# A change to a kernel

A Trainium2 kernel in Tile for eight cores. Each change is traced through the code before it is run; then its result is given, and at the end why.

## The inputs

From the reference program:

~~~python
D_MODEL = 1024
BATCH = 1
SEQ = 512
DEPTH = 2
GRID_W = 64
CTX_LEN = 256
D_FF = ((8 * D_MODEL // 3 + 255) // 256) * 256
HALF_STEP = 0.5
N_MOD = 9
RMS_EPS = 1e-6
NEG_INF = -1e30
CONV_CH = D_MODEL // 4
CONV_K = 3
POOL_CH = D_MODEL // 4
POOL_WINDOWS = (2, 4, 8, 16)
POOL_GROUP = POOL_CH // 4
NA_HEAD_DIM = 64
NA_CH = D_MODEL // 2
NA_HEADS = NA_CH // NA_HEAD_DIM
NA_KH_MAX = 8
NA_KW = 16
NA_QC = 16
NA_KB = NA_QC + NA_KW - 1
D_MIX = CONV_CH + POOL_CH + NA_CH
OFF_B = CONV_CH
OFF_C = 2 * CONV_CH
OFF_P = 3 * CONV_CH
OFF_Q = 3 * CONV_CH + POOL_CH
OFF_K = OFF_Q + NA_CH
OFF_V = OFF_K + NA_CH
D_IN = OFF_V + NA_CH
kernel_name = 'hybrid_conv_pool_neighbourhood_macaron_dit'
_drawn_inputs = setup_float32
def setup_float32(seed: int = 0) -> dict:
    key = jax.random.key(0)
    ks = jax.random.split(key, 16)
    f32 = jnp.float32
    nrm = lambda k, shape, s: jax.random.normal(k, shape, f32) * s
    return {
        'x': nrm(ks[0], (BATCH, SEQ, D_MODEL), 1.0),
        'c': nrm(ks[1], (BATCH, D_MODEL), 1.0),
        'ctx': nrm(ks[2], (BATCH, CTX_LEN, D_MODEL), 1.0),
        'c_ctx': nrm(ks[3], (D_MODEL,), 1.0),
        'w_mod': nrm(ks[4], (DEPTH, D_MODEL, N_MOD * D_MODEL), 0.5 * D_MODEL ** -0.5),
        'b_mod': nrm(ks[5], (DEPTH, N_MOD * D_MODEL), 0.01),
        'norm_g': 1.0 + nrm(ks[6], (DEPTH, 3, D_MODEL), 0.02),
        'ffn_w_in': nrm(ks[7], (DEPTH, 2, D_MODEL, 2 * D_FF), D_MODEL ** -0.5),
        'ffn_w_out': nrm(ks[8], (DEPTH, 2, D_FF, D_MODEL), D_FF ** -0.5),
        'w_in': nrm(ks[9], (DEPTH, D_MODEL, D_IN), D_MODEL ** -0.5),
        'conv_w': nrm(ks[10], (DEPTH, CONV_K, CONV_CH), CONV_K ** -0.5),
        'pool_w': nrm(ks[11], (DEPTH, len(POOL_WINDOWS), POOL_GROUP, POOL_GROUP), POOL_GROUP ** -0.5),
        'pool_scale': 1.0 + nrm(ks[12], (DEPTH, POOL_CH), 0.1),
        'rpb': nrm(ks[13], (DEPTH, NA_HEADS, 2 * NA_KH_MAX - 1, 2 * NA_KW - 1), 0.1),
        'w_out': nrm(ks[14], (DEPTH, D_MIX, D_MODEL), D_MIX ** -0.5),
        'final_g': 1.0 + nrm(ks[15], (D_MODEL,), 0.02),
    }
def setup_float32(seed=0):
    import zlib
    import numpy as np
    out = dict(_drawn_inputs(seed))
    spreads = {}
    factors = {'b_mod': 3.664, 'norm_g': 4.777, 'pool_scale': 10.053, 'rpb': 55.624, 'final_g': 8.216}
    for name, (base, spread) in spreads.items():
        noise = np.random.default_rng([zlib.crc32(name.encode()), seed]).standard_normal(out[name].shape)
        drawn = base * np.exp(spread * noise) if base else spread * noise
        out[name] = __import__('jax').numpy.asarray(drawn.astype(out[name].dtype))
    for name, factor in factors.items():
        out[name] = (out[name] * factor).astype(out[name].dtype)
    return out
def setup_inputs():
    return {k: jnp.asarray(v).astype(jnp.bfloat16) for k, v in setup_float32(0).items()}
~~~

## The kernel

This version passes the check below. Parts that the changes do not touch are left out, as marked.

~~~python
import ml_dtypes
import numpy as np
import concourse.bass as bass
from concourse import mybir
BF = mybir.dt.bfloat16
F32 = mybir.dt.float32
I32 = mybir.dt.int32
ACT = mybir.ActivationFunctionType
ALU = mybir.AluOpType
AXL = mybir.AxisListType
R8 = ("core_a", "core_b", "hbm")
D = 1024
FF = 352
KT = ((0, 128), (128, 128), (256, 96))
EPS = 1e-6
NEG = -1e30
MAGIC = 0x5F3759DF
BLOCKS = ((0, 1), (0, 1, 2), (1, 2, 3), (2, 3))
OFF_Q, OFF_K, OFF_V = 1024, 1536, 2048
GROUPS = [list(range(8))]
def input_shard_spec():
    return {
        "x": (None, R8, None),
        "ctx": (None, R8, None),
        "ffn_w_out": (None, None, R8, None),
        "conv_w": (None, None, R8),
        "rpb": (None, R8, None, None),
        "pool_w": (None, ("core_a", "core_b"), "hbm", None),
        "pool_scale": (None, ("core_a", "core_b")),
    }
def pool_matrix(n, w):
    t = np.arange(n)
    left = w // 2
    lo = np.clip(t - left, 0, n)
    hi = np.clip(t + w - left, 0, n)
    tp = t[:, None]
    m = ((tp >= lo) & (tp < hi)) / (hi - lo)[None, :]
    return m - np.eye(n)
# ... lines 39 to 66 left out
    eps = np.full((128, 32), EPS * D / 64 - hi)
# ... lines 68 to 70 left out
class Kernel:
    def __init__(self, tc, ins, outs):
        self.tc, self.nc, self.ins, self.out = tc, tc.nc, ins, outs[0]
        self.sem_next = 0
    def send(self, dst, src, **pattern):
        cc = self.cc
        sem = cc.sems[self.sem_next]
        self.sem_next += 1
        inc = cc.remote_dma_broadcast_einops(dst[:], src[:], remote_sem=sem, **pattern)
        cc.wait_inc(sem, inc, acquire=[dst[:]])
    def no_dep(self, later, earlier):
        for a in later:
            for b in earlier:
                self.tc.declare_no_dep(a.ins, b.ins, reason="disjoint parts of one tile")
    def gather(self, dst, src):
        self.send(dst, src, repeat="R p f -> S p R f")
    def alltoall(self, dst, src):
        self.send(dst, src, rearrange="R p S f -> S p R f")
    def load(self, out, in_, eng=None, after=None):
        d = (eng or self.nc.sync).dma_start(out=out, in_=in_)
        if after is not None:
            self.tc.add_manual_dep(
                d.ins, after.ins.name,
                mybir.DependencyInfo(mybir.DependencyClass.Sync, mybir.DependencyReason.DATA),
                reason="paced load")
        return d
    def plan(self, key, cost, out, in_):
        self.queue.append((key, cost, out, in_))
    def pop(self, budget):
        self.credit = min(self.credit + budget, 2.4) if budget else 0.0
        while self.queue and self.credit >= self.queue[0][1] - 0.3:
            self.credit -= self.pop1()
    def pop1(self):
        key, cost, out, in_ = self.queue.pop(0)
        self.load(out, in_, after=self.mark)
        return cost
    def need(self, key):
        while any(q[0] == key for q in self.queue):
            self.pop1()
    def modulation(self, wm, ntile, bias, land, name):
        nc = self.nc
        ps = self.pss.tile([128, 16, 2], F32, name="ps_mod", tag="S")
        for t in range(ntile):
            for j in range(8):
                nc.tensor.matmul(
                    ps[:, t, :], lhsT=wm[:, j, t * 128 : (t + 1) * 128], rhs=self.sc[:, j],
                    start=(j == 0), stop=(j == 7),
                )
        mine = self.res.tile([128, ntile * 2], F32, name=f"mod_{name}")
        self.mark = nc.vector.tensor_tensor(
            mine[:].rearrange("p (t v) -> p t v", v=2), ps[:, :ntile, :],
            bias[:].unsqueeze(2).to_broadcast([128, ntile, 2]), ALU.add,
        )
        self.gather(land, mine)
    v3 = staticmethod(lambda ap: ap.rearrange("p (m t) -> p m t", t=32))
    @staticmethod
    def per_m(ap):
        return ap.unsqueeze(2).to_broadcast([128, 8, 32])
    def square(self, s):
        sq = self.tmp.tile([128, 256], BF, name="sq")
        self.nc.scalar.activation(sq[:], self.x[s][:], ACT.Square)
        self.sq[s] = sq
    def mean_square(self, ss, s):
        nc, sq = self.nc, self.sq[s]
        nc.tensor.matmul(ss, lhsT=self.ones, rhs=self.eps, start=True, stop=False)
        for m in range(8):
            nc.tensor.matmul(ss, lhsT=self.ones, rhs=sq[:, m * 32 : (m + 1) * 32], start=False, stop=(m == 7))
    def rsqrt(self, ss, n, mid=None):
        nc = self.nc
        y = self.tmp.tile([128, 96], F32, name="rs0")
        nc.vector.tensor_scalar(y[:, :n].bitcast(I32), ss.bitcast(I32), -0.5, float(MAGIC), ALU.mult, ALU.add)
        if mid:
            mid()
        for it in range(2):
            a = self.tmp.tile([128, 96], F32, name="rsa")
            nc.vector.scalar_tensor_tensor(a[:, :n], y[:, :n], -0.5, y[:, :n], ALU.mult, ALU.mult)
            b = self.tmp.tile([128, 96], F32, name="rsb")
            nc.vector.tensor_tensor(b[:, :n], a[:, :n], ss, ALU.mult)
            y2 = self.tmp.tile([128, 96], F32, name=f"rs{it + 1}")
            nc.vector.scalar_tensor_tensor(y2[:, :n], b[:, :n], 1.5, y[:, :n], ALU.add, ALU.mult)
            y = y2
        return y
    def rstd(self, s, mid=None):
        ss = self.pss.tile([128, 32], F32, name="ps_ss", tag="S")
        self.mean_square(ss[:], s)
        return self.rsqrt(ss[:], 32, mid)[:, :32].unsqueeze(1).to_broadcast([128, 8, 32])
    def b1(self, s, part=3):
        nc, land, x = self.nc, self.yland[s], self.x[s]
        if part & 1:
            t1 = self.tmp.tile([128, 4, 256], BF, name="t1")
            nc.vector.tensor_tensor(t1[:], land[:, 0:4, :], land[:, 4:8, :], ALU.add)
            t2 = self.t2 = self.tmp.tile([128, 2, 256], BF, name="t2")
            nc.vector.tensor_tensor(t2[:], t1[:, 0:2, :], t1[:, 2:4, :], ALU.add)
        if part & 2:
            t2 = self.t2
            t3 = self.tmp.tile([128, 256], F32, name="t3", bufs=1)
            nc.vector.tensor_tensor(t3[:], t2[:, 0, :], t2[:, 1, :], ALU.add)
            nc.vector.tensor_tensor(x[:], x[:], t3[:], ALU.add)
    def b1_pe(self, s):
        nc, land, x = self.nc, self.yland[s], self.x[s]
        ps = self.psy.tile([128, 256], F32, name="ps_sum", tag="Y")
        for r in range(8):
            nc.tensor.matmul(ps[:], lhsT=self.ident, rhs=land[:, r, :], start=(r == 0), stop=(r == 7))
        nc.vector.tensor_tensor(x[:], x[:], ps[:], ALU.add)
        self.square(s)
    def b2(self, s, l, n, eng=None, mid=None):
        nc, x, v3 = self.nc, self.x[s], self.v3
        xs = self.tmp.tile([128, 256], F32, name="xs")
        (eng or nc.gpsimd).tensor_tensor(v3(xs[:]), v3(x[:]), self.per_m(self.G[l, n, s]), ALU.mult)
        rb = self.rstd(s, mid)
        hs = self.tmp.tile([128, 256], F32, name="hs")
        nc.vector.tensor_tensor(v3(hs[:]), v3(xs[:]), rb, ALU.mult)
        h = self.tmp.tile([128, 256], BF, name=f"h{s}")
        nc.vector.tensor_tensor(v3(h[:]), v3(hs[:]), self.per_m(self.shift[l, n, s]), ALU.add)
        self.gather(self.hland[s], h)
    def b2_ss(self, s):
        ss = self.pss.tile([128, 32], F32, name="ps_ss", tag="S")
        self.mean_square(ss[:], s)
        ms = self.ms[s] = self.tmp.tile([128, 32], F32, name="ms")
        self.nc.vector.tensor_copy(ms[:], ss[:])
    def pool_norm(self, s, g):
        x, v3, pool = self.x[s], self.v3, self.nc.gpsimd
        ms = self.ms[s]
        new = lambda name: self.tmp.tile([128, 32], F32, name=name, bufs=1)
        xs = self.tmp.tile([128, 256], F32, name="xs")
        pool.tensor_tensor(v3(xs[:]), v3(x[:]), self.per_m(g), ALU.mult)
        y = new("pr0")
        pool.tensor_scalar(y[:].bitcast(I32), ms[:].bitcast(I32), -0.5, float(MAGIC), ALU.mult, ALU.add)
        for it in range(2):
            a, b, c, y2 = new("pra"), new("prb"), new("prc"), new(f"pr{it + 1}")
            pool.tensor_tensor(a[:], y[:], y[:], ALU.mult)
            pool.tensor_tensor(b[:], a[:], ms[:], ALU.mult)
            pool.tensor_scalar(c[:], b[:], -0.5, 1.5, ALU.mult, ALU.add)
            pool.tensor_tensor(y2[:], c[:], y[:], ALU.mult)
            y = y2
        return xs, y[:].unsqueeze(1).to_broadcast([128, 8, 32])
    def b2_pool(self, s, l, n, pre=None):
        v3, pool = self.v3, self.nc.gpsimd
        xs, rb = pre or self.pool_norm(s, self.G[l, n, s])
        hs = self.tmp.tile([128, 256], F32, name="hs")
        pool.tensor_tensor(v3(hs[:]), v3(xs[:]), rb, ALU.mult)
        h = self.tmp.tile([128, 256], BF, name=f"h{s}")
        pool.tensor_tensor(v3(h[:]), v3(hs[:]), self.per_m(self.shift[l, n, s]), ALU.add)
        self.gather(self.hland[s], h)
    def y_store(self, y, ps, mp, i, gate, eng):
        eng = bool(eng)
        dst = y[:].rearrange("p S (m t) -> p m S t", t=32)[:, 2 * mp + i]
        src = ps[:, i, :].rearrange("p (S t) -> p S t", t=32)
        sc = gate[:, 2 * mp + i : 2 * mp + i + 1]
        if eng:
            self.mark = self.nc.vector.tensor_scalar(dst, src, sc, None, ALU.mult)
        else:
            self.mark = self.nc.scalar.activation(dst, src, ACT.Copy, scale=sc)
        for other, mp2, e in self.stored:
            if mp2 != mp and e != eng:
                self.no_dep([self.mark], [other])
        self.stored.append((self.mark, mp, eng))
        return self.mark
    def ffn(self, s, l, n, vec=(), loads=(1.1, 1.1, 1.1, 1.1)):
        nc = self.nc
        w1, w2 = self.w1[l, n], self.w2[l, n]
        gate = self.gate[l, 2 * n, s]
        land = self.hland[s][:].rearrange("p R (m t) -> p R m t", t=32)
        g = self.gpool.tile([128, 3, 256], BF, name="g")
        for kt, (o, sz) in enumerate(KT):
            ps = self.psa.tile([128, 2, 256], F32, name="ps_ab", tag="A")
            for half in range(2):
                for m in range(8):
                    c0 = half * FF + o
                    nc.tensor.matmul(ps[:sz, half, :], lhsT=w1[:, m, c0 : c0 + sz], rhs=land[:, :, m, :], start=(m == 0), stop=(m == 7))
            th = self.tmp.tile([128, 256], F32, name="th")
            self.mark = nc.scalar.activation(th[:sz, :], ps[:sz, 0, :], ACT.Tanh, scale=0.5)
            u = self.tmp.tile([128, 256], F32, name="u")
            nc.vector.scalar_tensor_tensor(u[:sz, :], th[:sz, :], 1.0, ps[:sz, 0, :], ALU.add, ALU.mult)
            nc.vector.tensor_tensor(g[:sz, kt, :], u[:sz, :], ps[:sz, 1, :], ALU.mult)
            self.pop(loads[kt])
            yield
        def mm(ps, i, m, kt):
            sz = KT[kt][1]
            return nc.tensor.matmul(ps[:, i, :], lhsT=w2[:sz, kt, m * 128 : (m + 1) * 128], rhs=g[:sz, kt, :],
                             start=(i == 0 and kt == 0), stop=(i == 1 and kt == 2))
        y = self.ypool.tile([128, 8, 256], BF, name=f"y{s}", tag="y", bufs=2)
        late = self.pss.tile([128, 4, 256], F32, name="ps_y2", tag="S")
        pss = [self.psy.tile([128, 2, 256], F32, name="ps_y", tag="Y")[:] for _ in range(2)] + [late[:, 0:2], late[:, 2:4]]
        for mp in range(3):
            for i in range(2):
                for kt in range(2):
                    mm(pss[mp], i, 2 * mp + i, kt)
        yield
        for mp in range(4):
            mms = [mm(pss[mp], i, 2 * mp + i, kt) for i in range(2) for kt in ((2,) if mp < 3 else range(3))]
            if mp == 3:
                self.no_dep(mms, stores)
            stores = [self.y_store(y, pss[mp], mp, i, gate, 2 * mp + i in vec) for i in range(2)]
            if mp == 1:
                yield
        self.stored.clear()
        self.alltoall(self.yland[s], y)
        self.pop(loads[3])
        yield
    def token_major(self, s, engs):
        land = self.hland[s][:].rearrange("p R (m t) -> p R m t", t=32)
        hb = self.gpool.tile([128, 8, 2, 128], BF, name="hb", bufs=2)
        for b in range(2):
            src = land[:, 4 * b : 4 * b + 4] if s == 2 else land[:, :, :, 16 * b : 16 * b + 16]
            engs[b].tensor_copy(hb[:, :, b, :].rearrange("p m (r c) -> p r m c", c=32 if s == 2 else 16), src)
        return hb
    def p_hb(self, s, engs):
        self.hb[s] = self.token_major(s, engs)
    def p_qk(self, s, l, kv_only=False):
        nc = self.nc
        w = self.win[l]
        land = self.hland[s][:].rearrange("p R (m t) -> p R m t", t=32)
        ps = self.psa.tile([128, 2, 256], F32, name="ps_in", tag="A")
        for m in range(8):
            nc.tensor.matmul(ps[:, 0, :], lhsT=w[:, m, 0:128], rhs=land[:, :, m, :], start=(m == 0), stop=(m == 7))
        kcopy = lambda: nc.vector.tensor_copy(self.k[s][0:64, :], ps[64:128, 0, :])
        if s != 0:
            kcopy()
        if not kv_only:
            if s == 2:
                nc.scalar.activation(self.q[s][0:64, :], ps[0:64, 0, :], ACT.Copy, scale=0.125)
            else:
                nc.scalar.activation(
                    self.q[s][0:64, :].rearrange("p (b r c) -> p r b c", b=2, c=16),
                    ps[0:64, 0, :].rearrange("p (r b c) -> p r b c", b=2, c=16), ACT.Copy, scale=0.125)
        return kcopy
    def p_gates(self, s, l):
        nc = self.nc
        w = self.win[l]
        land = self.hland[s][:].rearrange("p R (m t) -> p R m t", t=32)
        ps = self.psa.tile([128, 2, 256], F32, name="ps_in", tag="A")
        for m in range(8):
            nc.tensor.matmul(ps[:96, 1, :], lhsT=w[:, m, 128:224], rhs=land[:, :, m, :], start=(m == 0), stop=(m == 7))
        cs = self.tmp.tile([32, 256], F32, name="cs")
        nc.scalar.activation(cs[:], ps[64:96, 1, :], ACT.Copy)
        if s == 2:
            bt, ut = self.bC[:], self.uC[:, 1:257]
        else:
            bt = self.bX[:].rearrange("p (r c) -> p r c", c=64)[:, :, 32 * s : 32 * s + 32]
            ut = self.uX[:, 1:513].rearrange("p (r c) -> p r c", c=64)[:, :, 32 * s : 32 * s + 32]
        v = (lambda ap: ap) if s == 2 else (lambda ap: ap.rearrange("p (r c) -> p r c", c=32))
        nc.scalar.activation(bt, v(ps[32:64, 1, :]), ACT.Copy)
        ucopy = lambda: nc.vector.tensor_tensor(ut, v(ps[0:32, 1, :]), v(cs[:]), ALU.mult)
        if s != 0:
            ucopy()
        return ucopy
    def p_vals(self, s, l):
        nc, hb, w = self.nc, self.hb.pop(s), self.win[l]
        pv = self.psy.tile([128, 2, 96], F32, name="ps_vp", tag="Y")
        for b in range(2):
            for m in range(8):
                nc.tensor.matmul(pv[:, b, :], lhsT=hb[:, m, b, :], rhs=w[:, m, 224:320], start=(m == 0), stop=(m == 7))
        self.mark = nc.scalar.activation(self.vp[s][:], pv[:], ACT.Copy)
        self.pop(1.5)
    def conv(self, l, u, b, n, dst):
        nc = self.nc
        ps = self.psy.tile([128, 512], F32, name="ps_cv", tag="Y")
        for t in range(3):
            nc.tensor.matmul(ps[:32, :n], lhsT=self.cdiag[l][:, t * 32 : (t + 1) * 32], rhs=u[:, t : t + n], start=(t == 0), stop=(t == 2))
        for o, v in dst:
            nc.vector.tensor_tensor(o, v(ps[:32, :n]), v(b[:]), ALU.mult)
    def conv_x(self, l):
        nat = lambda s: (lambda ap: ap.rearrange("p (r c) -> p r c", c=64)[:, :, 32 * s : 32 * s + 32])
        self.conv(l, self.uX, self.bX, 512, [
            (self.mix[s][96:128, :].rearrange("p (r c) -> p r c", c=32), nat(s)) for s in range(2)])
    def soft_a(self, S, L):
        nc = self.nc
        mx = self.tmp.tile([128, 1], F32, name="mx")
        nc.vector.tensor_reduce(mx[:], S[:, :L], AXL.X, ALU.max, negate=True)
        p = self.tmp.tile([128, 640], BF, name="p")
        sm = self.tmp.tile([128, 1], F32, name="sm")
        nc.scalar.activation(p[:, :L], S[:, :L], ACT.Exp, bias=mx[:], accum_out=sm[:])
        return p, sm, L
    def soft_b(self, st):
        nc = self.nc
        p, sm, L = st
        ri = self.tmp.tile([128, 1], F32, name="ri")
        nc.vector.reciprocal(ri[:], sm[:])
        pn = self.tmp.tile([128, 640], BF, name="pn")
        nc.vector.tensor_scalar(pn[:, :L], p[:, :L], ri[:], None, ALU.mult)
        return pn
    def transpose_p(self, pn, nt, whole=False):
        nc = self.nc
        tp = self.psa.tile([128, 5, 128], BF, name="ps_t", tag="A")
        for i in range(nt):
            nc.tensor.transpose(tp[:, i, :], pn[:, i * 128 : (i + 1) * 128], self.ident)
        pt = self.tmp.tile([128, 5, 128], BF, name="pt")
        h = nt if whole else nt // 2
        nc.scalar.activation(pt[:, :h, :], tp[:, :h, :], ACT.Copy)
        if h < nt:
            nc.vector.tensor_copy(pt[:, h:nt, :], tp[:, h:nt, :])
        return pt
    def values(self, out_ps, pt, values):
        for i, v in enumerate(values):
            self.nc.tensor.matmul(out_ps, lhsT=v, rhs=pt[:, i, :], start=(i == 0), stop=(i == len(values) - 1))
    def c_scores(self):
        S = self.pss.tile([128, 2, 512], F32, name="ps_S", tag="S")
        for b in range(2):
            self.nc.tensor.matmul(S[:, b, 0:256], lhsT=self.q[2][:, b * 128 : (b + 1) * 128], rhs=self.k[2][:], start=True, stop=True)
        return [(S[:, b, :], 256) for b in range(2)]
    def c_transposes(self, st):
        nc = self.nc
        tp = self.psa.tile([128, 4, 128], BF, name="ps_t", tag="A")
        for b in range(2):
            for i in range(2):
                nc.tensor.transpose(tp[:, 2 * b + i, :], st[b][:, i * 128 : (i + 1) * 128], self.ident)
        pt = self.tmp.tile([128, 5, 128], BF, name="pt")
        nc.scalar.activation(pt[:, :4, :], tp[:], ACT.Copy)
        return [pt[:, 0:2, :], pt[:, 2:4, :]]
    def c_mix(self, pts):
        nc, mix = self.nc, self.mix[2]
        pp = self.psy.tile([128, 256], F32, name="ps_pool", tag="Y")
        for b in range(2):
            nc.tensor.matmul(pp[:96, :], lhsT=self.vp[2][:, b, :], rhs=self.ptab[:, 2048 + b * 256 : 2048 + (b + 1) * 256], start=(b == 0), stop=(b == 1))
        nc.scalar.activation(mix[64:96, :], pp[64:96, :], ACT.Copy)
        ops = self.psy.tile([128, 2, 128], F32, name="ps_o", tag="Y")
        for b in range(2):
            self.values(ops[:96, b, :], pts[b], [self.vp[2][:, i, :] for i in range(2)])
        nc.scalar.activation(mix[0:64, :], ops[0:64, :, :].rearrange("p b q -> p (b q)"), ACT.Copy)
    def mix_out(self, s, l, vec=True):
        nc, gate = self.nc, self.gate[l, 1, s]
        y = self.ypool.tile([128, 8, 256], BF, name=f"y{s}", tag="y", bufs=2)
        if s == 1:
            late = self.pss.tile([128, 4, 256], F32, name="ps_y2", tag="S")
        for mp in range(4):
            if s == 1 and mp > 1:
                ps = late[:, 2 * mp - 4 : 2 * mp - 2]
            else:
                pool, tag = ((self.psy, "Y"), (self.psa, "A"))[mp % 2 if s != 1 else 0]
                ps = pool.tile([128, 2, 256], F32, name="ps_yo", tag=tag)[:]
# ... lines 402 to 411 left out
    def x_scores(self, l, j):
# ... lines 413 to 415 left out
        L = 128 * len(blocks)
        S = self.pss.tile([128, 2, 512], F32, name="ps_S", tag="S")
# ... lines 418 to 435 left out
    def x_tr(self, j, pn):
        return self.transpose_p(pn, len(BLOCKS[j]) + 2, j == 3)
    def x_values(self, j, pt):
        blocks = BLOCKS[j]
        sj, bj = divmod(j, 2)
        vals = [self.vp[b // 2][:, b % 2, :] for b in blocks] + [self.vp[2][:, i, :] for i in range(2)]
        self.pop(1.0)
        ops = self.psy.tile([128, 128], F32, name="ps_o", tag="Y")
        self.values(ops[:96, :], pt, vals)
        mv = self.mix[sj][0:64, :].rearrange("p (r c) -> p r c", c=32)[:, :, 16 * bj : 16 * bj + 16]
        self.nc.scalar.activation(mv, ops[0:64, :].rearrange("p (r c) -> p r c", c=16), ACT.Copy)
    def x_pool(self, s):
        nc = self.nc
        pp = self.psy.tile([128, 256], F32, name="ps_pool", tag="Y")
        for b in range(4):
            nc.tensor.matmul(pp[:96, :], lhsT=self.vp[b // 2][:, b % 2, :], rhs=self.ptab[:, b * 512 + s * 256 : b * 512 + (s + 1) * 256], start=(b == 0), stop=(b == 3))
        nc.scalar.activation(self.mix[s][64:96, :], pp[64:96, :], ACT.Copy)
    def load_ffn(self, l, n):
        ins, res, pid = self.ins, self.res, self.pid
        key = f"ffn{l}{n}"
        w1 = self.w1[l, n] = res.tile([128, 8, 2 * FF], BF, name=f"w1_{l}{n}", tag="wmB" if (l, n) == (1, 1) else f"w1_{l}{n}")
        w2 = self.w2[l, n] = res.tile([128, 3, D], BF, name=f"w2_{l}{n}")
        src = ins["ffn_w_in"][l, n].rearrange("(m p) f -> p m f", p=128)
        for half in range(2):
# ... lines 460 to 465 left out
    def load_win(self, l):
        ins, pid = self.ins, self.pid
        w = self.win[l] = self.res.tile([128, 8, 320], BF, name=f"win{l}")
        src = ins["w_in"][l].rearrange("(m p) f -> p m f", p=128)
        for c0, n, o in ((0, 64, OFF_Q), (64, 64, OFF_K), (128, 32, 0), (160, 32, 256), (192, 32, 512), (224, 64, OFF_V), (288, 32, 768)):
            self.plan(f"win{l}", n / 90, w[:, :, c0 : c0 + n], src[:, :, bass.ds(pid * n + o, n)])
    def load_mixer(self, l):
        nc, ins, res, pid = self.nc, self.ins, self.res, self.pid
        key = f"mix{l}"
        wo = self.wo[l] = res.tile([128, D], BF, name=f"wo{l}")
        pw = res.tile([64, 32], BF, name=f"pw{l}")
        wp = res.tile([64, D], BF, name=f"wp{l}", tag="wp")
        psc = res.tile([64, 1], BF, name=f"psc{l}")
        cwb = res.tile([32, 3], BF, name=f"cwb{l}")
        cd = self.cdiag[l] = res.tile([32, 96], BF, name=f"cdiag{l}")
# ... lines 481 to 486 left out
        def fold():
            self.need(key)
            for t in range(3):
                nc.vector.tensor_tensor(cd[:, t * 32 : (t + 1) * 32], self.ident[0:32, 0:32], cwb[:, t : t + 1].to_broadcast([32, 32]), ALU.mult)
            psf = res.tile([64, 1], F32, name=f"pscf{l}")
            nc.scalar.activation(psf[:], psc[:], ACT.Copy)
            ps = res.tile([64, 32], BF, name=f"pws{l}")
            nc.scalar.activation(ps[:], pw[:], ACT.Copy, scale=psf[:])
            self.pws[l] = ps
        def fold1():
            ps = self.pws[l]
            pp = self.pss.tile([128, 2, 512], F32, name="ps_wp", tag="S")
            for hf in range(2):
                nc.tensor.matmul(pp[0:32, hf, :], lhsT=ps[:], rhs=wp[:, hf * 512 : (hf + 1) * 512], start=True, stop=True)
            nc.scalar.activation(wo[64:96, :], pp[0:32].rearrange("p h f -> p (h f)"), ACT.Copy)
        self.fold[l], self.fold[l, 1] = fold, fold1
    def load_bias(self, l):
        nc, res = self.nc, self.res
        key = f"bias{l}"
        raw = res.tile([128, 8, 48], BF, name=f"rawb{l}", tag="rawb")
        toe = nc.dram_tensor(f"rpb_toe{l}", [16, 15 * 48], BF)
# ... lines 508 to 510 left out
        bias = self.bias[l] = res.tile([128, 1280], BF, name=f"bias{l}", tag="late" if l else "bias0")
        def build():
            self.need(key)
            n = 0
            for j, blocks in enumerate(BLOCKS):
                for b in blocks:
                    nc.vector.tensor_tensor(
                        bias[:, n * 128 : (n + 1) * 128].rearrange("p (i k) -> p i k", k=16),
                        raw[:, :, 16 * (b - j + 1) : 16 * (b - j + 2)],
                        self.mask[:, n, :].unsqueeze(1).to_broadcast([128, 8, 16]), ALU.add)
                    n += 1
        self.build_bias[l] = build
    def run(self):
        tc = self.tc
        engines = {mybir.EngineType.PE, mybir.EngineType.Activation, mybir.EngineType.DVE, mybir.EngineType.SP, mybir.EngineType.Pool}
        with (
            tc.sbuf_pool(name="res", bufs=1) as self.res,
            tc.sbuf_pool(name="tmp", bufs=2) as self.tmp,
            tc.sbuf_pool(name="gp", bufs=2) as self.gpool,
            tc.sbuf_pool(name="yp", bufs=1) as self.ypool,
            tc.psum_pool(name="psa", bufs=2) as self.psa,
            tc.psum_pool(name="psy", bufs=2) as self.psy,
            tc.psum_pool(name="pss", bufs=2) as self.pss,
            tc.manual_schedule(engines=engines),
        ):
            self.body()
    def load_wmod(self, i):
        l, base, n = self.spans[i]
        ins, pid, res = self.ins, self.pid, self.res
        wm = res.tile([128, 8, n * 128], BF, name=f"wm{i}", tag="wmA" if i == 0 else "wmB")
        src = ins["w_mod"][l].rearrange("(p j) f -> p j f", j=8)
        step = 4 if i == 0 else 2
        for j in range(0, 8, step):
            self.plan(f"wm{i}", 0.1 * n * step, wm[:, j : j + step, :], src[:, j : j + step, bass.ds(pid * (n * 128) + base, n * 128)])
        bm = res.tile([128, n], BF, name=f"bm{i}")
        self.plan(f"wm{i}", 0.2, bm[:], ins["b_mod"][l, bass.ds(pid * (n * 128) + base, n * 128)].rearrange("(t p) -> p t", p=128))
        self.wms.append((wm, bm))
    def use_mod(self, i):
# ... lines 549 to 551 left out
        for a, n in enumerate({0: [0], 1: [1, 2], 2: [0, 1, 2]}[i]):
            b = 24 * a
            g1 = res.tile([128, 2, 8], F32, name=f"G{l}{n}")
            ga = res.tile([128, 2, 8], F32, name=f"ga{l}{n}")
            for vec in (1, 0):
                nc.vector.scalar_tensor_tensor(g1[:, vec, :], v[:, b + 8 : b + 16, vec], 1.0, self.ng[:, 3 * l + n, :], ALU.add, ALU.mult)
            for vec in (1, 0):
                nc.vector.tensor_scalar(ga[:, vec, :], v[:, b + 16 : b + 24, vec], 1.0 if n == 1 else 0.25, None, ALU.mult)
            for s in range(3):
                self.G[l, n, s] = g1[:, s // 2, :]
                self.shift[l, n, s] = v[:, b : b + 8, s // 2]
                self.gate[l, n, s] = ga[:, s // 2, :]
    @staticmethod
    def weave(gen, acts=None):
        for i, _ in enumerate(gen, 1):
            for a in (acts or {}).get(i, ()):
                a()
    def body(self):
# ... lines 570 to 572 left out
        ptab_d = nc.inline_tensor(ptab)
        self.w1, self.w2, self.win, self.wo, self.cdiag, self.bias, self.pws = {}, {}, {}, {}, {}, {}, {}
        self.G, self.shift, self.gate, self.sq, self.fold, self.build_bias = {}, {}, {}, {}, {}, {}
        self.stored, self.credit, self.queue, self.mark, self.wms, self.ms, self.hb = [], 0.0, [], None, [], {}, {}
        self.spans = ((0, 0, 3), (0, 3072, 6), (1, 0, 9))
        pid = self.pid = nc.sync.partition_id()
        self.grp = pid // 2
        hland = self.hland = [res.tile([128, 8, 256], BF, name=f"hland{s}") for s in range(3)]
        yland = self.yland = [res.tile([128, 8, 256], BF, name=f"yland{s}") for s in range(3)]
        mland = self.mland = [res.tile([128, 8, 2 * n], F32, name=f"mland{n}") for n in (3, 6, 9)]
        fland = [yland[2], hland[2]]
        cc = res.tile([128, 2, 8], BF, name="cc")
        self.load(cc[:, 0, :], ins["c"][0].rearrange("(p j) -> p j", j=8), nc.scalar)
        self.load(cc[:, 1, :], ins["c_ctx"].rearrange("(p j) -> p j", j=8), nc.scalar)
        xin = res.tile([64, D], BF, name="xin", tag="wp")
        ctxin = res.tile([32, D], BF, name="ctxin", tag="rawb")
        cst = self.cst = res.tile([128, 576], BF, name="cst")
        gin = res.tile([56, 128], BF, name="gin")
# ... lines 591 to 599 left out
        self.pop(1.0)
        self.ident, self.ones, self.eps, self.anti = cst[:, 0:128], cst[:, 128:256], cst[:, 256:288], cst[:, 288:416]
        self.mask = cst[:, 416:576].rearrange("p (n k) -> p n k", k=16)
        self.q = [res.tile([128, 256], BF, name=f"q{s}") for s in range(3)]
        self.k = [res.tile([128, 256], BF, name=f"k{s}") for s in range(3)]
        self.vp = [res.tile([128, 2, 96], BF, name=f"vp{s}") for s in range(3)]
        self.mix = [res.tile([128, 256], BF, name=f"mix{s}") for s in range(3)]
        self.uX = res.tile([32, 514], BF, name="uX")
        self.uC = res.tile([32, 258], BF, name="uC")
        self.bX = res.tile([32, 512], F32, name="bX")
        self.bC = res.tile([32, 256], F32, name="bC")
        zp = res.tile([1, 128], BF, name="zp")
# ... lines 612 to 617 left out
        th = res.tile([128, 16], F32, name="cth")
        ccf = cc[:].rearrange("p v j -> p (v j)")
        nc.scalar.activation(th[:], ccf, ACT.Tanh, scale=0.5)
        sc2 = res.tile([128, 16], F32, name="sc2")
        nc.vector.scalar_tensor_tensor(sc2[:], th[:], 1.0, ccf, ALU.add, ALU.mult)
        sc = res.tile([128, 2, 8], BF, name="sc")
        nc.vector.tensor_scalar(sc[:].rearrange("p v j -> p (v j)"), sc2[:], 0.5, None, ALU.mult)
        self.sc = sc[:].rearrange("p v j -> p j v")
        self.x = [res.tile([128, 256], F32, name=f"x{s}") for s in range(3)]
        v3 = self.v3
        tp = self.psa.tile([128, 8, 32], BF, name="ps_x", tag="A")
        for m in range(8):
            nc.tensor.transpose(tp[:, m, :], ctxin[:, m * 128 : (m + 1) * 128], self.ident[0:32, 0:32])
        nc.vector.tensor_copy(v3(self.x[2][:]), tp[:])
        self.square(2)
        tp = self.psa.tile([128, 8, 64], BF, name="ps_x", tag="A")
        for m in range(8):
            nc.tensor.transpose(tp[:, m, :], xin[:, m * 128 : (m + 1) * 128], self.ident[0:64, 0:64])
        for s in range(2):
            nc.scalar.activation(v3(self.x[s][:]), tp[:, :, s * 32 : (s + 1) * 32], ACT.Copy)
            self.square(s)
        ssc = self.pss.tile([128, 32], F32, name="ps_ss", tag="S")
        self.mean_square(ssc[:], 2)
        ngf = res.tile([128, 7, 8], F32, name="ngf")
        self.ng = ngf[:]
        xr3 = res.tile([128, 3, 256], F32, name="xr3", tag="late")
        xr = [xr3[:, s, :] for s in range(3)]
        with tc.collective(
            replica_groups=GROUPS,
            shared_outs=[t[:] for t in (*hland, *yland, *mland)],
            sems=38,
        ) as self.cc:
            wms, weave, ffn, b1, b2 = self.wms, self.weave, self.ffn, self.b1, self.b2
            def with_mod():
                self.modulation(wms[0][0], 3, wms[0][1], mland[0], "a")
                gt = self.psa.tile([128, 56], BF, name="ps_g", tag="A")
                nc.tensor.transpose(gt[:], gin[:], self.ident[0:56, 0:56])
                nc.vector.tensor_copy(ngf[:].rearrange("p n m -> p (n m)"), gt[:])
            rs = self.rsqrt(ssc[:], 32, with_mod)
            ssx = self.pss.tile([128, 64], F32, name="ps_ssx", tag="S")
            for s in range(2):
                self.mean_square(ssx[:, 32 * s : 32 * s + 32], s)
            nc.vector.tensor_tensor(v3(xr[2]), v3(self.x[2][:]), rs[:, :32].unsqueeze(1).to_broadcast([128, 8, 32]), ALU.mult)
            self.pop(2.0)
            self.load_wmod(1)
            rpb_pad = nc.dram_tensor("rpb_pad", [1, 1088], BF)
# ... lines 664 to 670 left out
            self.ptab = res.tile([128, 2560], BF, name="ptab")
# ... lines 672 to 676 left out
            for s in (2, 0, 1):
                if s == 0:
                    rs = self.rsqrt(ssx[:], 64)
                    for i in range(2):
                        nc.vector.tensor_tensor(v3(xr[i]), v3(self.x[i][:]), rs[:, 32 * i : 32 * i + 32].unsqueeze(1).to_broadcast([128, 8, 32]), ALU.mult)
                hs = self.tmp.tile([128, 256], F32, name="hs")
                nc.vector.tensor_tensor(v3(hs[:]), v3(xr[s]), self.per_m(self.G[0, 0, s]), ALU.mult)
                h = self.tmp.tile([128, 256], BF, name=f"h{s}")
                self.mark = nc.vector.tensor_tensor(v3(h[:]), v3(hs[:]), self.per_m(self.shift[0, 0, s]), ALU.add)
                self.gather(hland[s], h)
                if s == 2:
                    self.pop(1.0)
            self.need("ffn00")
            def mod(i, name):
                self.need(f"wm{i}")
                self.modulation(wms[i][0], self.spans[i][2], wms[i][1], mland[i], name)
            A = lambda f, *a: (lambda: f(*a))
            def slack(s, l, n, extra=()):
                e = dict(extra)
                return {
                    1: e.get(1, ()),
                    2: [A(b1, s, 1), *e.get(2, ())],
                    3: [*e.get(3, ()), A(b1, s, 2), A(self.square, s)],
                    4: e.get(4, ()),
                    5: e.get(5, ()),
                    6: [A(self.b2_ss, s), *e.get(6, ()), A(self.b2_pool, s, l, n)],
                }
# ... lines 704 to 736 left out
            self.mix_out(2, 0)
            s3 = self.mixer_x(0, s0, None, A(pe, 2), A(self.b2_pool_all, 2, 0, 2))
            s3 = self.soft_b(s3)
            self.need("ffn01")
            weave(ffn(2, 0, 1), {
                1: [A(pe, 0), lambda: self.x_values(3, self.x_tr(3, s3)), A(b2, 0, 0, 2)],
                2: [A(self.mix_out, 1, 0)], 6: [A(b1, 1), A(sq, 1)]})
            weave(ffn(0, 0, 1), slack(2, 1, 0, {1: [A(self.b2_ss, 1), A(self.b2_pool, 1, 0, 2)], 2: [A(mod, 2, "c")], 6: [A(self.use_mod, 2)]}))
            self.load_ffn(1, 1)
            self.need("ffn10")
            weave(ffn(1, 0, 1), slack(0, 1, 0))
            weave(ffn(2, 1, 0), slack(1, 1, 0, {1: [fold[1]], 3: [fold[1, 1]]}))
            weave(ffn(0, 1, 0), slack(2, 1, 1, {5: [bias[1]]}))
            weave(ffn(1, 1, 0, (2, 3, 6, 7), (1.1, 1.1, 0.0, 0.0)), {2: [A(b1, 0)], 3: [A(sq, 0)], 4: [A(self.b2_early, 0, 1, 1)], 6: [A(self.b2_late, 0, 1, 1)]})
            qk(2, 1, True)
            self.p_hb(2, (nc.vector, nc.vector))
            vals(2, 1)
            pe(1)
            self.warm(3)
            b2(1, 1, 1, None, hb0)
            k0 = qk(0, 1)
            u0 = gates(0, 1)
# ... lines 759 to 764 left out
            self.warm(3)
            s3 = self.mixer_x(1, s0, None, lambda: None, lambda: None)
            pe(0)
            s3 = self.soft_b(s3)
            self.warm(3)
            b2(0, 1, 2)
            self.x_values(3, self.x_tr(3, s3))
            self.mix_out(1, 1)
            self.warm(3)
            self.need("ffn11")
            weave(ffn(0, 1, 1), {1: [A(b1, 1)], 2: [A(sq, 1)], 3: [A(b2, 1, 1, 2)]})
            weave(ffn(1, 1, 1, (2, 3, 6, 7)), {2: [A(b1, 0, 1)], 3: [A(b1, 0, 2), A(sq, 0)]})
            self.final_pool(0)
            b1(1)
            sq(1)
            self.final(1)
        ov = self.out[0].rearrange("(r s t) (a f) -> s a t r f", r=8, s=2, a=4)
        for s in range(2):
            for a in range(4):
                (nc.sync, nc.scalar)[a % 2].dma_start(out=ov[s, a], in_=fland[s][32 * a : 32 * a + 32, :, :])
    def warm(self, n):
        ps = self.psa.tile([128, 512], F32, name="ps_w", tag="A")
        for _ in range(n):
            self.nc.tensor.matmul(ps[:], lhsT=self.ones, rhs=self.cst[:, 0:512], start=True, stop=True)
    def hbc(self):
        self.hb[2] = self.token_major(2, (self.nc.gpsimd, self.nc.gpsimd))
    def mixer_x(self, l, s0, done0, c1, c2):
        sa = self.soft_a
        self.p_hb(1, (self.nc.vector, self.nc.gpsimd))
        self.p_qk(1, l)
        self.p_gates(1, l)
# ... lines 796 to 817 left out
        self.x_values(2, p2)
        return s3
    def b2_early(self, s, l, n):
        self.b2_ss(s)
        self.pre = self.pool_norm(s, self.G[l, n, s])
    def b2_late(self, s, l, n):
        self.b2_pool(s, l, n, self.pre)
    def b2_pool_all(self, s, l, n):
        self.b2_ss(s)
        self.b2_pool(s, l, n)
    def final(self, s):
        nc, v3 = self.nc, self.v3
        xs = self.tmp.tile([128, 256], F32, name="xs")
        nc.vector.tensor_tensor(v3(xs[:]), v3(self.x[s][:]), self.per_m(self.ng[:, 6, :]), ALU.mult)
        self.final_out(s, xs, self.rstd(s), nc.vector)
    def final_pool(self, s):
        self.b2_ss(s)
        xs, rb = self.pool_norm(s, self.ng[:, 6, :])
        self.final_out(s, xs, rb, self.nc.gpsimd)
    def final_out(self, s, xs, rb, eng):
        nc = self.nc
        oc = self.tmp.tile([128, 2, 4, 32], BF, name="finc")
        rv = rb.rearrange("p (a h) t -> p h a t", h=2)
        xv = xs[:].rearrange("p (a h t) -> p h a t", h=2, t=32)
        for h in range(2):
            eng.tensor_tensor(oc[:, h], xv[:, h], rv[:, h], ALU.mult)
        tp = self.psa.tile([128, 2, 128], BF, name="ps_f", tag="A")
        for h in range(2):
            nc.tensor.transpose(tp[:, h, :], oc[:, h].rearrange("p a t -> p (a t)"), self.ident)
        ot = self.tmp.tile([128, 256], BF, name="fint")
        nc.scalar.activation(ot[:], tp[:].rearrange("p h f -> p (h f)"), ACT.Copy)
        self.gather((self.yland[2], self.hland[2])[s], ot)
def kernel(tc, ins, outs):
    Kernel(tc, ins, outs).run()
~~~

## The check

Each version is built for the chip and then run in the instruction-level simulator with its race detector on. The run must end, and the outputs must be finite and agree with the reference within bounds. A version can fail by a data race, a semaphore race, a deadlock, NaN or inf, wrong values, a read of memory that it has not written, or a refusal by the build. The simulator fills memory that was never written with NaN and refuses most reads of bytes that still belong to an earlier tile. Tile gives a tile its slot at its first write; tiles of one tag take their slots in the order in which the code first writes them, while other ready work may be reordered; a deadlock over slots is found when the kernel is built.

## Change 1, to the kernel above

~~~diff
--- before.py
+++ after.py
@@ -136,18 +136,18 @@
         for m in range(8):
             nc.tensor.matmul(ss, lhsT=self.ones, rhs=sq[:, m * 32 : (m + 1) * 32], start=False, stop=(m == 7))
     def rsqrt(self, ss, n, mid=None):
-        nc = self.nc
+        nc, P = self.nc, ss.shape[0]
         y = self.tmp.tile([128, 96], F32, name="rs0")
-        nc.vector.tensor_scalar(y[:, :n].bitcast(I32), ss.bitcast(I32), -0.5, float(MAGIC), ALU.mult, ALU.add)
+        nc.vector.tensor_scalar(y[:P, :n].bitcast(I32), ss.bitcast(I32), -0.5, float(MAGIC), ALU.mult, ALU.add)
         if mid:
             mid()
         for it in range(2):
             a = self.tmp.tile([128, 96], F32, name="rsa")
-            nc.vector.scalar_tensor_tensor(a[:, :n], y[:, :n], -0.5, y[:, :n], ALU.mult, ALU.mult)
+            nc.vector.scalar_tensor_tensor(a[:P, :n], y[:P, :n], -0.5, y[:P, :n], ALU.mult, ALU.mult)
             b = self.tmp.tile([128, 96], F32, name="rsb")
-            nc.vector.tensor_tensor(b[:, :n], a[:, :n], ss, ALU.mult)
+            nc.vector.tensor_tensor(b[:P, :n], a[:P, :n], ss, ALU.mult)
             y2 = self.tmp.tile([128, 96], F32, name=f"rs{it + 1}")
-            nc.vector.scalar_tensor_tensor(y2[:, :n], b[:, :n], 1.5, y[:, :n], ALU.add, ALU.mult)
+            nc.vector.scalar_tensor_tensor(y2[:P, :n], b[:P, :n], 1.5, y[:P, :n], ALU.add, ALU.mult)
             y = y2
         return y
     def rstd(self, s, mid=None):
@@ -212,10 +212,10 @@
         h = self.tmp.tile([128, 256], BF, name=f"h{s}")
         pool.tensor_tensor(v3(h[:]), v3(hs[:]), self.per_m(self.shift[l, n, s]), ALU.add)
         self.gather(self.hland[s], h)
-    def y_store(self, y, ps, mp, i, gate, eng):
+    def y_store(self, y, ps, mp, i, gate, eng, T=32):
         eng = bool(eng)
-        dst = y[:].rearrange("p S (m t) -> p m S t", t=32)[:, 2 * mp + i]
-        src = ps[:, i, :].rearrange("p (S t) -> p S t", t=32)
+        dst = y[:].rearrange("p S (m t) -> p m S t", t=T)[:, 2 * mp + i]
+        src = ps[:, i, : 8 * T].rearrange("p (S t) -> p S t", t=T)
         sc = gate[:, 2 * mp + i : 2 * mp + i + 1]
         if eng:
             self.mark = self.nc.vector.tensor_scalar(dst, src, sc, None, ALU.mult)
@@ -226,30 +226,32 @@
                 self.no_dep([self.mark], [other])
         self.stored.append((self.mark, mp, eng))
         return self.mark
-    def ffn(self, s, l, n, vec=(), loads=(1.1, 1.1, 1.1, 1.1)):
-        nc = self.nc
+    def ffn(self, s, l, n, vec=(), loads=(1.1, 1.1, 1.1, 1.1), half=None):
+        nc = self.nc
+        T, t0 = (32, 0) if half is None else (16, 16 * half)
+        N = 8 * T
         w1, w2 = self.w1[l, n], self.w2[l, n]
         gate = self.gate[l, 2 * n, s]
-        land = self.hland[s][:].rearrange("p R (m t) -> p R m t", t=32)
+        land = self.hland[s][:].rearrange("p R (m t) -> p R m t", t=32)[:, :, :, t0 : t0 + T]
         g = self.gpool.tile([128, 3, 256], BF, name="g")
         for kt, (o, sz) in enumerate(KT):
             ps = self.psa.tile([128, 2, 256], F32, name="ps_ab", tag="A")
-            for half in range(2):
+            for ab in range(2):
                 for m in range(8):
-                    c0 = half * FF + o
-                    nc.tensor.matmul(ps[:sz, half, :], lhsT=w1[:, m, c0 : c0 + sz], rhs=land[:, :, m, :], start=(m == 0), stop=(m == 7))
+                    c0 = ab * FF + o
+                    nc.tensor.matmul(ps[:sz, ab, :N], lhsT=w1[:, m, c0 : c0 + sz], rhs=land[:, :, m, :], start=(m == 0), stop=(m == 7))
             th = self.tmp.tile([128, 256], F32, name="th")
-            self.mark = nc.scalar.activation(th[:sz, :], ps[:sz, 0, :], ACT.Tanh, scale=0.5)
+            self.mark = nc.scalar.activation(th[:sz, :N], ps[:sz, 0, :N], ACT.Tanh, scale=0.5)
             u = self.tmp.tile([128, 256], F32, name="u")
-            nc.vector.scalar_tensor_tensor(u[:sz, :], th[:sz, :], 1.0, ps[:sz, 0, :], ALU.add, ALU.mult)
-            nc.vector.tensor_tensor(g[:sz, kt, :], u[:sz, :], ps[:sz, 1, :], ALU.mult)
+            nc.vector.scalar_tensor_tensor(u[:sz, :N], th[:sz, :N], 1.0, ps[:sz, 0, :N], ALU.add, ALU.mult)
+            nc.vector.tensor_tensor(g[:sz, kt, :N], u[:sz, :N], ps[:sz, 1, :N], ALU.mult)
             self.pop(loads[kt])
             yield
         def mm(ps, i, m, kt):
             sz = KT[kt][1]
-            return nc.tensor.matmul(ps[:, i, :], lhsT=w2[:sz, kt, m * 128 : (m + 1) * 128], rhs=g[:sz, kt, :],
+            return nc.tensor.matmul(ps[:, i, :N], lhsT=w2[:sz, kt, m * 128 : (m + 1) * 128], rhs=g[:sz, kt, :N],
                              start=(i == 0 and kt == 0), stop=(i == 1 and kt == 2))
-        y = self.ypool.tile([128, 8, 256], BF, name=f"y{s}", tag="y", bufs=2)
+        y = self.ypool.tile([128, 8, N], BF, name=f"y{s}", tag="y", bufs=2)
         late = self.pss.tile([128, 4, 256], F32, name="ps_y2", tag="S")
         pss = [self.psy.tile([128, 2, 256], F32, name="ps_y", tag="Y")[:] for _ in range(2)] + [late[:, 0:2], late[:, 2:4]]
         for mp in range(3):
@@ -261,11 +263,11 @@
             mms = [mm(pss[mp], i, 2 * mp + i, kt) for i in range(2) for kt in ((2,) if mp < 3 else range(3))]
             if mp == 3:
                 self.no_dep(mms, stores)
-            stores = [self.y_store(y, pss[mp], mp, i, gate, 2 * mp + i in vec) for i in range(2)]
+            stores = [self.y_store(y, pss[mp], mp, i, gate, 2 * mp + i in vec, T) for i in range(2)]
             if mp == 1:
                 yield
         self.stored.clear()
-        self.alltoall(self.yland[s], y)
+        self.alltoall(self.yland[s][:, :, 8 * t0 : 8 * t0 + N], y)
         self.pop(loads[3])
         yield
     def token_major(self, s, engs):
@@ -580,7 +582,7 @@
         hland = self.hland = [res.tile([128, 8, 256], BF, name=f"hland{s}") for s in range(3)]
         yland = self.yland = [res.tile([128, 8, 256], BF, name=f"yland{s}") for s in range(3)]
         mland = self.mland = [res.tile([128, 8, 2 * n], F32, name=f"mland{n}") for n in (3, 6, 9)]
-        fland = [yland[2], hland[2]]
+        fland = [yland[2], hland[2], yland[0]]
         cc = res.tile([128, 2, 8], BF, name="cc")
         self.load(cc[:, 0, :], ins["c"][0].rearrange("(p j) -> p j", j=8), nc.scalar)
         self.load(cc[:, 1, :], ins["c_ctx"].rearrange("(p j) -> p j", j=8), nc.scalar)
@@ -645,7 +647,7 @@
         with tc.collective(
             replica_groups=GROUPS,
             shared_outs=[t[:] for t in (*hland, *yland, *mland)],
-            sems=38,
+            sems=40,
         ) as self.cc:
             wms, weave, ffn, b1, b2 = self.wms, self.weave, self.ffn, self.b1, self.b2
             def with_mod():
@@ -773,15 +775,16 @@
             self.warm(3)
             self.need("ffn11")
             weave(ffn(0, 1, 1), {1: [A(b1, 1)], 2: [A(sq, 1)], 3: [A(b2, 1, 1, 2)]})
-            weave(ffn(1, 1, 1, (2, 3, 6, 7)), {2: [A(b1, 0, 1)], 3: [A(b1, 0, 2), A(sq, 0)]})
-            self.final_pool(0)
-            b1(1)
-            sq(1)
-            self.final(1)
-        ov = self.out[0].rearrange("(r s t) (a f) -> s a t r f", r=8, s=2, a=4)
-        for s in range(2):
+            weave(ffn(1, 1, 1, (2, 3, 6, 7), half=0), {4: [A(b1, 0)]})
+            weave(ffn(1, 1, 1, (2, 3, 6, 7), half=1), {1: [A(self.final, 0, fland[0])], 3: [A(self.tail_sum, 1, 0)], 4: [A(self.final, 1, fland[1], 0)]})
+            self.tail_sum(1, 1)
+            self.final(1, fland[2], 1)
+        ov = self.out[0].rearrange("(r s h t) (a f) -> s h a t r f", r=8, s=2, h=2, a=4)
+        for i, (s, half) in enumerate(((0, None), (1, 0), (1, 1))):
+            T = 32 if half is None else 16
+            o = self.out[0].rearrange("(r s t) (a f) -> s a t r f", r=8, s=2, a=4)[s] if half is None else ov[s, half]
             for a in range(4):
-                (nc.sync, nc.scalar)[a % 2].dma_start(out=ov[s, a], in_=fland[s][32 * a : 32 * a + 32, :, :])
+                (nc.sync, nc.scalar)[a % 2].dma_start(out=o[a], in_=fland[i][T * a : T * a + T, :, :])
     def warm(self, n):
         ps = self.psa.tile([128, 512], F32, name="ps_w", tag="A")
         for _ in range(n):
@@ -825,27 +828,36 @@
     def b2_pool_all(self, s, l, n):
         self.b2_ss(s)
         self.b2_pool(s, l, n)
-    def final(self, s):
-        nc, v3 = self.nc, self.v3
-        xs = self.tmp.tile([128, 256], F32, name="xs")
-        nc.vector.tensor_tensor(v3(xs[:]), v3(self.x[s][:]), self.per_m(self.ng[:, 6, :]), ALU.mult)
-        self.final_out(s, xs, self.rstd(s), nc.vector)
-    def final_pool(self, s):
-        self.b2_ss(s)
-        xs, rb = self.pool_norm(s, self.ng[:, 6, :])
-        self.final_out(s, xs, rb, self.nc.gpsimd)
-    def final_out(self, s, xs, rb, eng):
-        nc = self.nc
-        oc = self.tmp.tile([128, 2, 4, 32], BF, name="finc")
-        rv = rb.rearrange("p (a h) t -> p h a t", h=2)
-        xv = xs[:].rearrange("p (a h t) -> p h a t", h=2, t=32)
-        for h in range(2):
-            eng.tensor_tensor(oc[:, h], xv[:, h], rv[:, h], ALU.mult)
+    def tail_sum(self, s, half=None, pe=True):
+        nc = self.nc
+        T, t0 = (32, 0) if half is None else (16, 16 * half)
+        x = self.v3(self.x[s][:])[:, :, t0 : t0 + T]
+        land = self.yland[s][:, :, 8 * t0 : 8 * t0 + 8 * T]
+        ps = self.psy.tile([128, 256], F32, name="ps_sum", tag="Y")
+        for r in range(8):
+            nc.tensor.matmul(ps[:, : 8 * T], lhsT=self.ident, rhs=land[:, r, :], start=(r == 0), stop=(r == 7))
+        nc.vector.tensor_tensor(x, x, ps[:, : 8 * T].rearrange("p (m t) -> p m t", t=T), ALU.add)
+    def final(self, s, dst, half=None):
+        nc = self.nc
+        T, t0 = (32, 0) if half is None else (16, 16 * half)
+        P = 4 * T
+        x = self.v3(self.x[s][:])[:, :, t0 : t0 + T]
+        sq = self.tmp.tile([128, 8, 4, T], BF, name="sq4", tag="t1")
+        nc.scalar.activation(sq[:], x.unsqueeze(2).to_broadcast([128, 8, 4, T]), ACT.Square)
+        oc = self.tmp.tile([128, 2, 4, T], BF, name="finc")
+        nc.vector.tensor_tensor(
+            oc[:].rearrange("p h a t -> p a h t"), x.rearrange("p (a h) t -> p a h t", h=2),
+            self.ng[:, 6, :].rearrange("p (a h) -> p a h", h=2).unsqueeze(3).to_broadcast([128, 4, 2, T]), ALU.mult)
+        ss = self.pss.tile([128, 1], F32, name="ps_ss", tag="S")
+        nc.tensor.matmul(ss[:P], lhsT=self.ones[:, :P], rhs=self.eps[:, 0:1], start=True, stop=False)
+        for m in range(8):
+            nc.tensor.matmul(ss[:P], lhsT=sq[:, m].rearrange("p a t -> p (a t)"), rhs=self.ones[:, 0:1], start=False, stop=(m == 7))
         tp = self.psa.tile([128, 2, 128], BF, name="ps_f", tag="A")
         for h in range(2):
-            nc.tensor.transpose(tp[:, h, :], oc[:, h].rearrange("p a t -> p (a t)"), self.ident)
+            nc.tensor.transpose(tp[:P, h, :], oc[:, h].rearrange("p a t -> p (a t)"), self.ident)
+        rs = self.rsqrt(ss[:P], 1)
         ot = self.tmp.tile([128, 256], BF, name="fint")
-        nc.scalar.activation(ot[:], tp[:].rearrange("p h f -> p (h f)"), ACT.Copy)
-        self.gather((self.yland[2], self.hland[2])[s], ot)
+        nc.scalar.activation(ot[:P], tp[:P].rearrange("p h f -> p (h f)"), ACT.Copy, scale=rs[:P, 0:1])
+        self.gather(dst[:P], ot[:P])
 def kernel(tc, ins, outs):
     Kernel(tc, ins, outs).run()
~~~

### Trace

1. Hunks in order.
- `rsqrt`: slices every operand to `[:P]`, `P = ss.shape[0]`; tags rs0, rsa, rsb, rs1, rs2.
- `y_store`: parameter `T`; `y` viewed with `t=T`, `ps[:, i, : 8 * T]`.
- `ffn`: parameter `half`, `T, t0, N`; token slice of `hland`; tags A, Y, S; `y` becomes `[128, 8, N]`.
- `ffn` end: `alltoall` into `yland[s][:, :, 8*t0 : 8*t0+N]`.
- `fland` gains `yland[0]`.
- `sems` 38 to 40.
- Tail: `ffn(1,1,1)` runs twice, `final` three times, `tail_sum` twice; new output DMAs.
- `final_pool`, `final_out` removed; `tail_sum` (tag Y) and new `final` (tags t1, finc, S, A, fint).

2. Semaphores. The old tail had 3 sends after `ffn(0,1,1)`: one alltoall, two gathers. The new tail has 2 alltoalls and 3 gathers. That is 2 more, and 38 + 2 = 40 covers `sem_next`. Each send takes its own semaphore.

3. Halved `ffn`. For half 0: T=16, t0=0, N=128; `land[:, :, m, :]` is `[128, 8, 16]`, 128 columns in order (R, t), matching `ps[:sz, ab, :128]`. In `mm`, only `i == 0 and kt == 0` starts. The Trainium skill, PSUM — Partial Sum Buffer, states that a first matmul clears the written-bits of the whole bank on its quadrants. So i=1 (columns 256..383) finds clear bits at kt=0, overwrites, then adds. `late[:, 0:2]` and `late[:, 2:4]` are separate 2 KiB banks, which keeps `no_dep(mms, stores)` true at mp=3. `y_store` writes all 8 m of `[p, m, S, 16]`; `y` is fully written.

4. Layout of `yland[1]`. Half 0 lands at columns 0..127, half 1 at 128..255, each as (m, t16). Does the reader agree? `tail_sum` takes `yland[s][:, :, 8*t0 : 8*t0+8*T]` and views the sum with `t=T` against `v3(x)[:, :, t0:t0+T]`: same columns, same order. `b1(1)`, which assumes t=32, is last called in `ffn(0,1,1)`, on the full-width `mix_out` result.

5. Order in the tail. `b1(0)` at step 4 of half 0 reads `yland[0]` after the `wait_inc(..., acquire=[dst[:]])` of `ffn(0,1,1)`. `tail_sum(1,0)` at step 3 of half 1 follows the half-0 alltoall, and `final(1, fland[1], 0)` at step 4 follows it. `sq(0)` is gone, and the new `final` squares `x` itself.

6. Slots, tag S (2 slots). At step 1 of half 1, half 0's `late` is finished, so `final(0)` gets `ss`. The tile `late` of half 1 is first written in the `mp in range(3)` loop before yield 4; `ss` of `final(1,0)` takes the second slot and is released after `rsqrt`. No cycle. Tag Y: `tail_sum` at step 3 writes `ps_sum` before the two `ps_y` tiles are written, and its reader, the DVE add, does not depend on them. Tag A: `tp` at step 1 lies between kt=0 and kt=1; its last reader needs only `rs`. Tag y: `y0`, half 0, half 1 rotate through 2 slots, each freed by its send. Tag t1: `sq4` is 8·4·32·2 = 2048 B, equal to `t1` at 4·256·2. PSUM does not grow.

7. Arithmetic of `final`. `sq[:, m]` is `[128, (a t)]`, P columns, four copies of x². `matmul(ss[:P], lhsT=sq[:, m], rhs=self.ones[:, 0:1])` sums over partitions per token, the same products as `mean_square` with operands swapped. The eps matmul uses `ones[:, :P]` and `eps[:, 0:1]`; the printed `eps = np.full((128, 32), ...)` is constant over columns, the rest of `tables` is left out. `ss` row (a, t) therefore holds the mean square of token t. `oc[p, h, a, t] = x[p, m=2a+h, t] · g[p, m]`; the transpose gives `tp[(a t), h, p]`, feature a·256 + h·128 + p, and `scale=rs[:P, 0:1]` matches rows (a, t). For P=64 every instruction touches partitions 0..63 only, so no unwritten row is read. Rounding to bf16 now occurs before the scale, with the same relative error.

8. Legality. `ss` is one fp32 column; the transposes write even runs of 128 bf16. In `rsqrt` each DVE instruction has at most one PSUM input, and all inputs start at partition 0. ScalarE reads `tp` (tag A) while DVE reads `ss` (tag S): different banks. Access patterns have at most three free dims. Whether the collective takes a 64-partition source or a column slice as destination, the Trainium skill does not say; no verdict rests there.

9. Output DMAs. Token index is r·64 + s·32 + h·16 + t. `ov[s, half][a]` is `[16, 8, 256]`, `fland[i][16a : 16a+16]` likewise; a=3 reads rows 48..63, all written by the 64-row gather. For i=0, rows 0..127 and T=32. All 512 tokens are covered once.

10. Reuse of landing buffers by remote writes. `yland[2]` and `hland[2]` were last read far earlier, with many collectives between. The new one is `yland[0]`: `self.final(1, fland[2], 1)` makes every core write `yland[0][:64]` on every peer. The last reader is `b1(0)` on DVE (`land[:, 0:4, :]`, `land[:, 4:8, :]`). Can core A's write reach core B before B's read ends? A's gather needs `tail_sum(1,1)`, which waits for the half-1 alltoall, which needs B's half-1 `y`. B's `y` comes from DVE stores (m = 2, 3, 6, 7) issued after `b1(0)`. The Trainium skill, PSUM — Partial Sum Buffer, states that the VectorE queue is strict FIFO. Another chain exists: `t1` (the read) feeds `t2`, `t3`, `x[0]`, then `final(0)` and B's gather into `yland[2]`. A waits for that gather through `wait_inc`, but which engine holds that wait is not printed. Also on B: `sq4` of `final(1,0)` and `ss`/`tp` of `final(0)` depend on `x[0]`, and `tp` holds a tag A slot. With 2 slots, order kt0, `tp`, kt1, kt2, the kt2 `ps_ab` reuses the slot of `tp` and waits for its release. So read of `yland[0]` → `x[0]` → `oc` → `tp` → kt2 matmuls → `g` → `y` → alltoall → A. This chain is all semaphores and closes the suspicion.

11. The two halves of `yland[1]`. A peer's half-1 write (columns 128..255) may overlap in time with the local `tail_sum(1,0)` reading 0..127; the bytes are disjoint, and each acquire names its slice. The half-0 write against the earlier `b1(1)`: a peer's half 0 needs `hland[1]`, gathered from `b2(1,1,2)`, which reads `x[1]` after `b1(1)`. Ordered by data.

12. Weighing. No certain fault was found in shapes, slots, semaphore counts or values. The riskiest new access is the last gather into `yland[0][:64]`, closed by the tag A slot reuse after `tp` in `final(0)` and by `wait_inc(sem, inc, acquire=[dst[:]])` of the half-1 alltoall. The residual risk is a refusal of the sliced collective operands, which the printed lines do not decide. The version is expected to pass.

Verdict before the run: it passes the check (chance of passing: 66 in 100).

### Result

The version passed the check.

## Why change 1 passed

A near version read memory that it had not written, or went out of bounds:

~~~text
concourse.bass_interp.WorkerFailure: Worker process crashed during simulation: 1 (exit code 1), 2 (exit code 1), 3 (exit code 1), 4 (exit code 1), 5 (exit code 1), 6 (exit code 1), 7 (exit code 1), 8 (exit code 1)
Worker 1 raised RuntimeError: Attempt to read data for psum tensor ps_ss_3281 (id: 181) accessed memory that's potentially conflicting with
- ps_ss_3176 (line 851, id: 173)
~~~

From that version to this one:

~~~diff
--- before.py
+++ after.py
@@ -137,16 +137,16 @@
             nc.tensor.matmul(ss, lhsT=self.ones, rhs=sq[:, m * 32 : (m + 1) * 32], start=False, stop=(m == 7))
     def rsqrt(self, ss, n, mid=None):
-        nc = self.nc
+        nc, P = self.nc, ss.shape[0]
         y = self.tmp.tile([128, 96], F32, name="rs0")
-        nc.vector.tensor_scalar(y[:, :n].bitcast(I32), ss.bitcast(I32), -0.5, float(MAGIC), ALU.mult, ALU.add)
+        nc.vector.tensor_scalar(y[:P, :n].bitcast(I32), ss.bitcast(I32), -0.5, float(MAGIC), ALU.mult, ALU.add)
         if mid:
             mid()
         for it in range(2):
             a = self.tmp.tile([128, 96], F32, name="rsa")
-            nc.vector.scalar_tensor_tensor(a[:, :n], y[:, :n], -0.5, y[:, :n], ALU.mult, ALU.mult)
+            nc.vector.scalar_tensor_tensor(a[:P, :n], y[:P, :n], -0.5, y[:P, :n], ALU.mult, ALU.mult)
             b = self.tmp.tile([128, 96], F32, name="rsb")
-            nc.vector.tensor_tensor(b[:, :n], a[:, :n], ss, ALU.mult)
+            nc.vector.tensor_tensor(b[:P, :n], a[:P, :n], ss, ALU.mult)
             y2 = self.tmp.tile([128, 96], F32, name=f"rs{it + 1}")
-            nc.vector.scalar_tensor_tensor(y2[:, :n], b[:, :n], 1.5, y[:, :n], ALU.add, ALU.mult)
+            nc.vector.scalar_tensor_tensor(y2[:P, :n], b[:P, :n], 1.5, y[:P, :n], ALU.add, ALU.mult)
             y = y2
         return y
@@ -856,5 +856,5 @@
         for h in range(2):
             nc.tensor.transpose(tp[:P, h, :], oc[:, h].rearrange("p a t -> p (a t)"), self.ident)
-        rs = self.rsqrt(ss[:], 1)
+        rs = self.rsqrt(ss[:P], 1)
         ot = self.tmp.tile([128, 256], BF, name="fint")
         nc.scalar.activation(ot[:P], tp[:P].rearrange("p h f -> p (h f)"), ACT.Copy, scale=rs[:P, 0:1])
~~~

The version holds because, in `final`, every read of the PSUM tile `ss` stays inside the rows that were written. With `half` set, `T = 16` and `P = 4 * T` = 64. The nine matmuls write `ss[:P]` only, so partitions 64..127 of that tag S slot keep the bytes of an earlier tile. `rs = self.rsqrt(ss[:P], 1)` passes 64 rows, and `P = ss.shape[0]` narrows `y`, `a`, `b` and `y2` to the same rows.

The near version called `self.rsqrt(ss[:], 1)` with `y[:, :n]`, reading all 128 partitions. The message reports a read of `ps_ss_3281` conflicting with `ps_ss_3176`, likely the `ss` of `final(1, fland[1], 0)` against the full-height `ss` of `final(0, fland[0])`; it does not name the calls. The deciding rule comes from the check and the message: most reads of bytes that still belong to an earlier tile are refused, this one among them. The other callers of `rsqrt` are safe because `mean_square` writes all 128 partitions.

In the near version the stale rows fed only rows 64..127 of `rs`, which `scale=rs[:P, 0:1]` ignores, so outputs on a chip would likely be unaffected (not run). The pass settles nothing about the chip.

The trace in hindsight. Step 7 decided it: for P=64 every read of `ss`, `tp` and `rs` stays in rows 0..63. Its words "every instruction touches partitions 0..63 only" are false: the Square, the `oc` product and the matmul and transpose inputs span 128 partitions. Its remark on rounding is also wrong: the value is now rounded to bf16 twice, in `oc` before the scale and in `ot` after it, where the old code rounded the scaled value once. Step 10's "which engine holds that wait is not printed" misreads `wait_inc`: by default it holds no engine; later accesses to acquired buffers wait. Step 10 is also false where it says that `sq4` of `final(1,0)` depends on `x[0]`: that call squares `x[1]`. The tag A chain does the closing. Which slot the kt2 `ps_ab` takes is not printed, but `tp` needs `x[0]` and is first written before the kt1 and kt2 `ps_ab` tiles. Step 2's base of 38 sends and step 7's `eps` rest on left-out lines. The result settles step 8's doubt for the build and simulator: a 64-partition gather and a column-sliced alltoall destination are accepted.

To carry over. When a change makes matmuls write only `[:P]` of a pooled PSUM tile, follow that tile into every helper it is passed to and check that each read is cut to the same partitions.
